# A change to a kernel

A Trainium2 kernel in raw Bass. Each change is traced through the code before it is run; then its result is given, and at the end why.

## The inputs

From the reference program:

~~~python
D_MODEL = 1024
BATCH = 1
SEQ = 512
DEPTH = 2
GRID_W = 64
CTX_LEN = 256
HEAD_DIM = 64
BLOCK = 128
EPS = 1e-6
ROPE_THETA = 10000.0
NEG_INF = -1e30
A_HEADS = 4
A_KV_HEADS = 2
WINDOW = 128
B_HEADS = 4
B_Q_RANK = 192
B_KV_RANK = 128
B_NOPE = 64
B_ROPE = 32
B_V = 64
C_HEADS = 4
C_QK = 32
C_V = 64
D_HEADS = 4
D_KV_HEADS = 2
N_EXPERTS = 16
CAPACITY_FACTOR = 2
D_EXPERT = 1024
A_COLS = A_HEADS * HEAD_DIM + 2 * A_KV_HEADS * HEAD_DIM
B_COLS = B_Q_RANK + B_KV_RANK + B_ROPE
C_COLS = 4 * C_HEADS * C_QK + C_HEADS * C_V
D_COLS = D_HEADS * HEAD_DIM + 2 * D_KV_HEADS * HEAD_DIM
IN_COLS = A_COLS + B_COLS + C_COLS + D_COLS
COL_SPLITS = (A_COLS, A_COLS + B_COLS, A_COLS + B_COLS + C_COLS)
MIX_WIDTH = A_HEADS * HEAD_DIM + B_HEADS * B_V + C_HEADS * C_V + D_HEADS * HEAD_DIM
kernel_name = "hybrid_parallel_heads_diffusion_block"
_drawn_inputs = setup_inputs
def setup_inputs(seed: int = 0) -> dict:
    key = jax.random.key(seed)
    ks = jax.random.split(key, 24)
    D, L = D_MODEL, DEPTH
    def nrm(i, shape, s):
        return jax.random.normal(ks[i], shape, jnp.float32) * s
    def gain(i, shape):
        return 1.0 + nrm(i, shape, 0.02)
    return {
        "x": nrm(0, (BATCH, SEQ, D), 1.0),
        "c": nrm(1, (BATCH, D), 1.0),
        "ctx": nrm(2, (BATCH, CTX_LEN, D), 1.0),
        "c_ctx": nrm(3, (D,), 1.0),
        "w_mod": nrm(4, (L, D, 6 * D), 0.5 * D ** -0.5),
        "b_mod": nrm(5, (L, 6 * D), 0.02),
        "g_attn": gain(6, (L, D)),
        "g_ffn": gain(7, (L, D)),
        "w_in": nrm(8, (L, D, IN_COLS), D ** -0.5),
        "a_sink": nrm(9, (L, A_HEADS), 0.5),
        "b_q_norm": gain(10, (L, B_Q_RANK)),
        "b_w_uq": nrm(11, (L, B_Q_RANK, B_HEADS * (B_NOPE + B_ROPE)), B_Q_RANK ** -0.5),
        "b_kv_norm": gain(12, (L, B_KV_RANK)),
        "b_w_ukv": nrm(13, (L, B_KV_RANK, B_HEADS * (B_NOPE + B_V)), B_KV_RANK ** -0.5),
        "c_lambda": nrm(14, (L, 4, C_QK), 0.1),
        "c_subln": gain(15, (L, C_V)),
        "d_q_norm": gain(16, (L, HEAD_DIM)),
        "d_k_norm": gain(17, (L, HEAD_DIM)),
        "w_out": nrm(18, (L, MIX_WIDTH, D), MIX_WIDTH ** -0.5),
        "w_router": nrm(19, (L, D, N_EXPERTS), D ** -0.5),
        "w_gate": nrm(20, (L, N_EXPERTS, D, D_EXPERT), D ** -0.5),
        "w_up": nrm(21, (L, N_EXPERTS, D, D_EXPERT), D ** -0.5),
        "w_down": nrm(22, (L, N_EXPERTS, D_EXPERT, D), D_EXPERT ** -0.5),
        "g_final": gain(23, (D,)),
    }
def setup_inputs(seed=0):
    import zlib
    import numpy as np
    out = dict(_drawn_inputs(seed))
    spreads = {}
    factors = {'g_attn': 8.0,
     'g_ffn': 5.832,
     'a_sink': 8.0,
     'b_q_norm': 8.0,
     'b_w_uq': 2.691,
     'b_kv_norm': 8.0,
     'c_lambda': 2.997,
     'c_subln': 8.0,
     'd_q_norm': 8.0,
     'd_k_norm': 8.0,
     'g_final': 2.905}
    for name, (base, spread) in spreads.items():
        noise = np.random.default_rng([zlib.crc32(name.encode()), seed]).standard_normal(out[name].shape)
        drawn = base * np.exp(spread * noise) if base else spread * noise
        out[name] = __import__('jax').numpy.asarray(drawn.astype(out[name].dtype))
    for name, factor in factors.items():
        out[name] = (out[name] * factor).astype(out[name].dtype)
    return out
~~~

## The kernel

This version passes the check below. Parts that the changes do not touch are left out, as marked.

~~~python
import math
from contextlib import ExitStack
import concourse.bass as bass
import numpy as np
from concourse import mybir
f32 = mybir.dt.float32
f32r = mybir.dt.float32r
u32 = mybir.dt.uint32
ALU = mybir.AluOpType
ACT = mybir.ActivationFunctionType
AX = mybir.AxisListType
P = 128
D, L = 1024, 2
KD = D // P
CTX, LAT = 256, 512
TC, TL = CTX // P, LAT // P
TT = TC + TL
# ... lines 18 to 31 left out
SECTIONS = [("B", 512, B_QR, 352), ("A", 0, 256, 512), ("C2", 1376, 0, 256), ("D", 1632, 256, 512),
# ... lines 33 to 98 left out
def norm_steps(plan):
    at = {pv // TURNS: n for n, (_, _, pv, _, _) in enumerate(plan) if pv is not None and pv % TURNS == 11}
    at[max(at)] = 1 + max(n for n, entry in enumerate(plan) if entry[4] is not None)
    return {n: i for i, n in at.items()}
def uses_act(sec, t):
    return not (SECTIONS[sec][0] == "C1" and t >= TC)
def uses_dve(sec, t):
    name = SECTIONS[sec][0]
    return name in ("B", "D") or (name in ("A", "C1") and t >= TC)
ACT_DONE = np.cumsum([uses_act(*s) for s in STEPS])
DVE_DONE = np.cumsum([uses_dve(*s) for s in STEPS])
def k_jobs(tau):
    out = []
    if 0 <= tau < NSTEP and SECTIONS[STEPS[tau][0]][0] in ("A", "C1", "D"):
        out.append(tau)
    if 0 <= tau - 2 < TT:
# ... lines 115 to 121 stand in the diff
MOD_T_AT = {2 + 3 * g + 2: g + 1 for g in range(MOD_FRONT - 1)}
MOD_ADD_AT = {2 + 3 * g + 1: g + 1 for g in range(MOD_FRONT - 1)}
MOD_SLOTS = 3
K_ORDER = [j for tau in range(NSTEP + 3) for j in k_jobs(tau)]
NSTAGE = 12
TURN_AT = {(8, 1): (0,), (8, 2): (1,), (9, 0): (2,), (9, 1): (3,), (9, 2): (4,), (10, 0): (5,), (10, 1): (6,), (10, 2): (7,)}
TURN_AT_2 = {(8, 0): (0,), (8, 1): (1,), (9, 0): (2, 3), (9, 1): (4,), (10, 0): (5,), (10, 1): (6, 7)}
SUMS_STORED_AT, SUMS_LOADED_AT = 6, (NQ - 1) * NSTAGE + 6
def last_order(l):
    return (2, 0, 1) if l == 0 else (0, 1)
def combine_jobs(tiles):
    return [(t, h) for t in tiles for h in range(2)]
# ... lines 134 to 139 left out
def jobs_through(plan, job):
    n = len(Q_PLACE)
    last = max(i for _, _, _, jobs, _ in plan for _, i, _ in jobs)
    for _, _, _, jobs, _ in plan + [(None, None, None, [("T", last, 0), ("O", last, 0), ("O", last, 1)], None)]:
# ... lines 144 to 147 left out
def backbone_program(nc, A, out):
    ctx = ExitStack()
    with ctx:
# ... lines 151 to 157 left out
        X = sb("X", TT * D)
        ident = sb("ident", P)
        iota = sb("iota", LAT)
        modrow = sb("modrow", L * 3 * 512)
# ... lines 162 to 188 left out
        AR = 38912
        arena_at = nc.sbuf_base
        ar = sb("arena", AR)
        assert nc.sbuf_base == arena_at + 4 * AR
        gtb = ar[:, AR - 2 * D:AR]
        def gate(n):
            a = AR - 2 * D + (n * 512 + D) % (2 * D)
# ... lines 196 to 206 left out
        KT, VV, QN = 0, 6144, 10752
# ... lines 208 to 216 left out
        RINGS = (FIRST_SLOTS, [(X, 0), (tables, 0)] + ARENA_SLOTS + [(ar, 35840), (modrow, 0)])
        OPEN = ({0: AFTER_SCORES, 2: AFTER_VALUES, 7: AFTER_LOGITS}, {0: AFTER_SCORES, 3: AFTER_VALUES, 8: AFTER_LOGITS})
        def ring(l, j, a=0, n=2048):
            t, at = RINGS[l][j % NSLOT[l]]
            return t[:, at + a:at + a + n]
        SW = (384, 256)
        NSLOT, TILES_AT = (11, 17), (22784, 26624)
        def places(l):
# ... lines 225 to 230 left out
            assert at <= TMP
# ... lines 232 to 235 left out
            assert at <= TMP
# ... lines 237 to 246 left out
        def normed_row(l, i):
            if i == len(TILES[l]) - 1:
                return ar[:, WOUT + (KD - 1) * D:WOUT + KD * D]
            old = view(modrow, 0, P, 0, (1536, 2), (1, 512)) if l == 0 else modrow[:, 0:D]
# ... lines 251 to 260 left out
        def bank(b, p0=0, n=P, col=0, w=512):
            t, c = BANKS[b]
            return t[p0:p0 + n, c + col:c + col + w]
# ... lines 264 to 270 left out
        s_mused, s_scm, s_mrow, s_mT, s_mcol = (sem(n) for n in (
# ... lines 272 to 278 left out
        s_out = sem("out_stored")
        s_fin = sem("final_ready")
        s_g = [sem(f"first_rows{i}") for i in range(3)]
        s_sum, s_addl, s_addc = sem("sums_moved"), sem("latent_rows_added"), sem("context_rows_added")
        s_xd, s_lgx, s_lgxc = sem("rows_stored"), sem("context_logits"), sem("context_logits_copied")
        def sems(l, names):
            return {n: sem(f"{n}_{l}") for n in names.split()}
        Z = [sems(l, "sq xn ht htev htevd proj pact pdve dsq bsq bt btev bs bsa bsd kn kpe kt "
                     "S nb P T PTa PTd O mj me gp ge ce") for l in range(L)]
        once = {n: sem(n) for n in "open want gd gt gtev rbp rb fg fgev yh yl wb wo lgev pe_ex prb at dup dupT ffn_done xready fxn_sq fxn xr lp st xt xtd lgp lgpc xp done silu prod hp Cn bn qs he y win0 win1 mixed Og xg cp".split()}
        for z in Z:
            z.update(once)
# ... lines 291 to 304 stand in the diff
            return 2 * ((l * TT + i) * 3 + n + 1)
        def hidden_tile(l, q, g):
            return l * NQ * (SW[0] // P) + q * (SW[l] // P) + g + 1
        def last_group(l, q, g):
            return last_order(l).index(g) if q == NQ - 1 else g
        def combine_index(l, q):
            return COMBINED[l].index(q)
        def split_tile(l, q, g):
            return l * len(COMBINED[0]) * (SW[0] // P) + combine_index(l, q) * (SW[l] // P) + last_group(l, q, g) + 1
        block = ctx.enter_context(nc.Block())
        PLANS = [attention_plan(list(range(TT))), attention_plan(list(range(TC, TT)))]
        TILES = [list(range(TT)), list(range(TC, TT))]
        NCONST = 4 + 4 * L
        rows = nc.dram_tensor("normed_rows", (NTOK, D), f32).ap()
        sums = nc.dram_tensor("summed_rows", (NTOK, D), f32).ap()
        FP = [places(l) for l in range(L)]
        def rounded(name, cols, at):
            return nc.alloc_sbuf_tensor_at(name, [P, cols], f32r, offset=arena_at + 4 * at)
# ... lines 323 to 329 stand in the diff
        gfin = modrow[:, 2048:2048 + D]
        @block.sync
        def _(sp):
            def load(dst, src, s, columns=False):
                sp.dma_start(dst, src, allow_slow_non_contiguous=columns).then_inc(s, 16)
            def mod_chunk(n):
                l, r, k = MOD_CHUNKS[n]
                w = A["w_mod"][l, k * P:(k + 1) * P, r * 2048:(r + 1) * 2048]
                if n < KD:
                    load(ar[:, M_RING + n * SLOT:M_RING + (n + 1) * SLOT], w, s_w[n])
                    return
                i = (n - KD) % MOD_SLOTS
                if n - KD >= MOD_SLOTS:
                    sp.wait_ge(s_mused, n - MOD_SLOTS + 1)
                elif i == 0:
                    sp.wait_ge(s_mused, 1)
                else:
                    sp.wait_ge(s_mused, KD) if i == 1 else sp.wait_ge(Z[0]["ht"], 2 * TT)
# ... lines 348 to 353 left out
            for g in range(PAIRS):
                src = A["ctx"][0, 0:2 * P, :] if g == 0 else A["x"][0, (g - 1) * 2 * P:g * 2 * P, :]
                load(X[:, 2 * g * D:(2 * g + 2) * D].rearrange("p (t d) -> p t d", t=2), src.rearrange("(t p) d -> p t d", p=P), s_xt[g])
            for n in range(KD):
                mod_chunk(n)
            mod_next = [KD]
# ... lines 360 to 370 left out
            for l in range(L):
                z = Z[l]
                def up_projections():
                    load(tables[0:96, WUQ:WUKV].rearrange("p (k n) -> p k n", k=2), A["b_w_uq"][l].rearrange("(k p) n -> p k n", p=96), z["wb"])
                    load(tables[:, WUKV:MASK], A["b_w_ukv"][l], z["wb"])
                def section_rows(sec, k0, k1):
                    _, c0, _, nc_ = SECTIONS[sec]
                    at = WIN + sec % 2 * 4096
                    load(ar[:, at + k0 * nc_:at + k1 * nc_].rearrange("p (k n) -> p k n", k=k1 - k0),
                         A["w_in"][l, k0 * P:k1 * P, c0:c0 + nc_].rearrange("(k p) n -> p k n", p=P), z[f"win{sec % 2}"])
                if l:
                    up_projections()
                    sp.wait_ge(z["done"], groups_done(l - 1, NQ - 1, 7, 2))
                    section_rows(0, 0, WIN_EARLY)
                    sp.wait_ge(z["yl"], split_tile(l - 1, NQ - 1, last_order(l - 1)[-1]))
# ... lines 386 to 392 stand in the diff
                        mod_chunk(n)
                        mod_next[0] += 1
                    if sec >= 2:
                        sp.wait_ge(z["proj"], (sec - 1) * TT)
                    if l == 0 or sec:
                        section_rows(sec, 0, KD)
                    if l == 0 and sec == 0:
# ... lines 400 to 406 stand in the diff
                sp.wait_ge(z["proj"], NSTEP)
                for k, w in ((0, A["w_out"][l, 0:256, :]), (6, A["w_out"][l, 768:1024, :])):
                    for b in range(2):
                        load(view(ar, 64 * b, 64, WOUT + k * D, (D, 2), (1, D)),
# ... lines 411 to 417 stand in the diff
                        sp.wait_ge(z["fgev"], 4 * L)
                    if l == 0 and j == NSLOT[l] - 1:
                        sp.wait_ge(s_xd, 16 * TT)
                    last = j - NSLOT[l]
                    if 0 <= last < FIRST[l]:
                        sp.wait_ge(s_mused, MOD_FRONT * KD + last + 1)
# ... lines 424 to 431 stand in the diff
                    if l == 0 and n == SUMS_STORED_AT * QUAD:
                        sp.wait_ge(z["xr"], TT)
                        sp.dma_start(sums.rearrange("(t p) d -> p t d", p=P), X[:, :].rearrange("p (t d) -> p t d", t=TT)).then_inc(s_sum, 16)
                    if l == 0 and n == SUMS_LOADED_AT * QUAD:
                        sp.wait_ge(s_addl, 16 * QUAD * (NQ - 1))
                        sp.wait_ge(s_addc, 16 * QUAD * (NQ - 1))
                        load(X[:, :].rearrange("p (t d) -> p t d", t=TT), sums.rearrange("(t p) d -> p t d", p=P), s_sum)
                    q, st, e = n // (NSTAGE * QUAD), n // QUAD % NSTAGE, n % QUAD
                    w, kq, slot = A[("w_gate", "w_up", "w_down")[st // 4]], st % 4, ring(l, j)
                    load(slot.rearrange("p (k n) -> p k n", k=2),
                         w[l, q * QUAD + e, kq * 256:(kq + 1) * 256, :].rearrange("(p k) n -> p k n", k=2), s_w[j % NSLOT[l]])
            sp.wait_ge(Z[L - 1]["fgev"], 4 * L)
# ... lines 444 to 450 left out
        def _(pool):
            nc.gpsimd.memset(modrow[:, :], 0.0).then_inc(s_bm0, 1)
# ... lines 453 to 460 left out
            for l in range(L):
# ... lines 462 to 479 left out
                def added(q):
# ... lines 481 to 483 left out
                    for e in range(QUAD):
                        g, p0 = e // 2, e % 2 * CAP_L
                        pool.wait_ge(z["y"], hidden_tile(l, q, g))
# ... lines 487 to 493 left out
                        pool.wait_ge(z["y"], hidden_tile(l, q, 2))
# ... lines 495 to 521 left out
        def _(pe):
# ... lines 523 to 534 left out
            def mod_mult(n):
# ... lines 536 to 545 left out
                        rhs = t[:, a:a + 512]
                    last = mm(bank(2, 32 * j, 32), scm[:, k * 32:(k + 1) * 32], rhs, k == 0, k == 7)
                last.then_inc(s_mused, 1)
            def mod_transpose(g, b=2):
                pe.wait_ge(s_mrow, g + 1)
                for t in range(4):
                    if g % 3:
                        row = view(modrow, 0, P, g * 512 + t // 2 * 256 + t % 2, (2, P))
                    else:
                        row = modrow[:, g * 512 + t * P:g * 512 + (t + 1) * P]
                    last = tr(bank(b, col=t * P, w=P), row)
                last.then_inc(s_mT, 1)
# ... lines 558 to 563 stand in the diff
                for c in range(4):
                    last = mm(bank(b, 32 * c, 32), scm[:, k * 32:(k + 1) * 32], ring(0, j, c * 512, 512), False, k == KD - 1)
                last.then_inc(s_mused, 1)
            for n in range(KD // 2):
                mod_mult(n)
            for l in range(L):
                z = Z[l]
                def gates(sec, sent, banks, which=range(4)):
                    for n in which:
                        s, jj = n // 2, n % 2
                        j = 2 * (sec % 2) + jj
                        mm(bank(banks[n]), view(ident, 0, P, 32 * j + s, (0, P)),
                           modrow[:, l * 1536 + sec // 2 * 512:l * 1536 + sec // 2 * 512 + 512]).then_inc(z[sent], 1)
# ... lines 577 to 587 left out
                if l == 0:
                    for n in range(KD // 2, KD):
                        mod_mult(n)
                    mod_transpose(0)
# ... lines 592 to 624 left out
                for tau in range(NSTEP + 4):
                    for t in EARLY.get(tau, ()) if l == 0 else ():
                        turned(t)
                    if tau < NSTEP:
                        sec, t = STEPS[tau]
                        _, _, nq, ncol = SECTIONS[sec]
# ... lines 631 to 641 left out
                        for k in range(KD):
# ... lines 643 to 646 left out
                            if l == 0 and k == 4 and tau in MOD_T_AT:
                                mod_transpose(MOD_T_AT[tau])
# ... lines 649 to 673 left out
                            pe.wait_ge(z["htev"], TT)
                            pe.wait_ge(z["htevd"], TT)
                        noq = l == L - 1 and b < TC
                        if not noq:
                            for j in range(2):
                                mm(bank(6, w=384), ar[0:96, CQT + j * P:CQT + (j + 1) * P], tables[0:96, WUQ + j * 384:WUQ + (j + 1) * 384],
                                   j == 0, j == 1)
                        mm(bank(7), ar[:, CKVT:CKVT + P], tables[:, WUKV:MASK]).then_inc(z["bs"], 1)
                    if tau == NSTEP:
                        pe.wait_ge(z["pact"], int(ACT_DONE[NSTEP - TT - 1]))
                        pe.wait_ge(z["pdve"], int(DVE_DONE[NSTEP - TT - 1]))
                        pe.wait_ge(z["bsd"], TT)
# ... lines 686 to 691 stand in the diff
                        name = SECTIONS[sec][0]
                        pe.wait_ge(z["kn"], n + 1)
                        if n >= 2:
                            pe.wait_ge(z["kt"], n - 1)
                        kb = KN + n % 2 * 384
                        if name == "B":
                            for h in range(4):
                                last = tr(bank(3 + n % 2, 0, 96, h * P, P), ar[:, kb + h * 96:kb + (h + 1) * 96])
                        else:
                            for h in range(2 if name == "C1" else 1):
                                last = tr(bank(3 + n % 2, col=h * P, w=P), ar[:, kb + h * P:kb + h * P + P])
                        last.then_inc(z["kpe"], 1)
# ... lines 704 to 716 left out
                def turn_rows(n, h):
# ... lines 718 to 724 left out
                    for x in range(4):
                        k = 4 * h + x
                        last = tr(bank(c % 3, col=x * P, w=P), view(X, 0, P, tiles[n] * D + k // 2 * 256 + k % 2, (2, P)))
# ... lines 728 to 756 left out
                for step, (s, v, pv, jobs, ahead) in enumerate(PLANS[l]):
# ... lines 758 to 782 left out
                    if v is not None:
# ... lines 784 to 793 left out
                        for n, (_, at) in enumerate(places_of(tiles[i], LAST_SLOT[u])):
# ... lines 795 to 797 left out
                    if pv is not None:
# ... lines 799 to 801 left out
                        kt = [k for k, _ in places_of(tiles[i], LAST_SLOT[u])]
                        if pv >= 4 and (u % 4 == 0 if 8 <= u < 12 else u % 4 == 1):
                            pe.wait_ge(z["Og"], 4 * (l * TT + i) + u // 4)
                        if 8 <= u < 12:
                            for n, k in enumerate(kt):
                                a, b = PT[pv % 3] + n * P, VV + k * 768 + VCOL[u]
                                last = mm(psO[:, u % 4 * P:(u % 4 + 1) * P], ar[:, a:a + P], ar[:, b:b + P], n == 0, n == len(kt) - 1)
                            last.then_inc(z["O"], 1)
                        elif u % 2:
                            for n, k in enumerate(kt):
                                for h in range(2):
                                    a, b = PT[(pv - 1 + h) % 3] + n * P, VV + k * 768 + VCOL[u] + 64 * h
# ... lines 814 to 821 left out
                            pe.wait_ge(z["S"], len(tiles) * SLOTS)
# ... lines 823 to 843 left out
                early_logits(4, lat_tiles)
                turn_rows(n_tiles - 1, 0)
                turn_rows(n_tiles - 1, 1)
                if ctx_tiles:
                    by_token(ctx_tiles)
                by_token(lat_tiles).then_inc(z["lp"], 1)
                last_logits(0)
                last_logits(1)
                pe.wait_ge(z["prb"], 2 * l + 1)
                affinities(tl[:-1])
                pe.wait_ge(z["lp"], 2 * l + 2)
                pe.sem_inc(z["open"], 1)
# ... lines 856 to 873 stand in the diff
                NX = W // P
                CJ = combine_jobs(tl)
                turns = TURN_AT if wc else TURN_AT_2
                stl_r, yh_r, yl_r = STLR[l], YHR[l], YLR[l]
                free = {b: None for b in range(8)}
                def take(b):
                    if free[b]:
                        pe.wait_ge(*free[b])
                def turn_tokens(q, x):
                    b = 6 + x % 2
                    take(b)
                    pe.wait_ge(z["xg"], 16 * (l * (NQ - 1) * (SW[0] // P) + NX * q))
                    for i in range(NX):
                        last = tr(bank(b, col=i * P, w=P), features(F["XG"] + i * D, x))
                    last.then_inc(z["gp"], 1)
                    free[b] = (z["ge"], KD * q - 4 + x + 1)
                def turn_hidden(q, g):
                    pe.wait_ge(z["prod"], hidden_tile(l, q, g))
                    for b in range(2):
                        take(6 + b)
                        for c in range(4):
# ... lines 895 to 905 stand in the diff
                            pe.wait_ge(z["yl"], split_tile(l, q, groups[-1]))
                        for g in groups:
                            a = 2 * LAT + t * P if g == 2 else g * LAT + (t - TC) * P
                            mm(bank(b), stl_r[:, a:a + P], view(yh_r, 0, P, 4 * h * W + g * P, (W, 4), (1, P)), g == groups[0], False)
                            r = g * D + h * 512
# ... lines 911 to 916 stand in the diff
                    if st == 0 and q == 0:
                        pe.wait_ge(z["ge"], g + 1)
                        pe.wait_ge(z["gd"], 4 * l + g + 1)
                    elif st == 0:
                        pe.wait_ge(z["y"], hidden_tile(l, q - 1, g))
                        pe.wait_ge(z["ge"], KD * (q + 1) - 4)
                    elif q == 0 and m == 0 and g == 0:
                        pe.wait_ge(z["ge"], kq + 1)
                        pe.wait_ge(z["gd"], 4 * l + kq + 1)
                    elif st == 4:
                        pe.wait_ge(z["silu"], hidden_tile(l, q, g))
                    elif st == 8:
                        pe.wait_ge(z["he"], 2 * hidden_tile(l, q, g))
# ... lines 930 to 937 left out
                    for h in range(2):
                        for k in range(2):
                            for e in experts:
                                a = src + (2 * kq + k) * W + col + e * n
                                r = ring(l, FIRST[l] + (q * NSTAGE + st) * QUAD + e, k * D + h * 512, 512)
# ... lines 943 to 945 left out
                for i in range(NX):
                    pe.wait_ge(s_g[i], 16 * (l + 1))
                    for x in range(KD):
# ... lines 949 to 951 left out
                        if i == NX - 1:
# ... lines 953 to 955 left out
                for q in range(NQ):
                    for st in range(NSTAGE):
                        for g in last_order(l) if (q, st) == (NQ - 1, NSTAGE - 1) else range(NX):
# ... lines 959 to 963 left out
                            if st == 7 and g == NX - 1:
# ... lines 965 to 975 left out
        def _(act):
            def a_(o, i, f=ACT.Copy, **kw):
                return nc.scalar.activation(o, i, f, **kw)
# ... lines 979 to 984 left out
            load(vec[V_BKV:V_BKV + L, :], A["b_kv_norm"], s_vec)
            load(vecq, A["b_q_norm"].rearrange("l (k p) -> (l k) p", p=96), s_vec)
            load(ident[:, :], A["ident"], s_vec)
            for t in range(TT):
                act.wait_ge(s_xt[t // 2], 16)
                if t:
                    act.wait_ge(Z[0]["sq"], t)
                a_(ar[:, JUNK:JUNK + D], X[:, t * D:(t + 1) * D], ACT.Square, accum_out=ss[:, t:t + 1]).then_inc(Z[0]["sq"], 1)
            act.wait_ge(s_vt, 1)
            a_(sc[:, :], bank(0, w=2 * KD), ACT.Silu).then_inc(s_silu, 1)
            act.wait_ge(s_bm0, 1)
            for j in range(4):
# ... lines 997 to 1002 stand in the diff
                mj = 0
                def job(kind, i, r):
                    nonlocal mj
                    t = tiles[i]
                    mj += 1
                    if kind == "O":
                        return
                    if kind == "Q" and i == 0 and r == 0:
                        act.wait_ge(z["proj"], NSTEP)
                    act.wait_ge(z["mj"], mj)
                    b = (7, 6, 5, 7)[r] if kind == "Q" and i == 0 else 7
                    qt = QT + i % 2 * QTILES * P
# ... lines 1015 to 1021 left out
                    last.then_inc(z["me"], 1)
                def modulated_low(t):
                    if t == 0:
                        act.wait_ge(s_eff, 1 + l)
                    act.wait_ge(z["ht"], 2 * t + 1)
                    s = 0 if t >= TC else 1
                    for k in range(4):
                        h = HT0 + k * NTOK + t * P
                        last = a_(ar[:, h:h + P], bank(4 + 2 * (t % 2), col=k * P, w=P), ACT.Identity,
                                  scale=eff[:, l * 32 + s * 8 + k:l * 32 + s * 8 + k + 1],
                                  bias=modcol[:, l * 96 + s * 8 + k:l * 96 + s * 8 + k + 1])
                    last.then_inc(z["htev"], 1)
# ... lines 1034 to 1039 stand in the diff
                            a_(lam[:, k * 8 + 2:k * 8 + 4], lam[:, k * 8:k * 8 + 2], ACT.Exp).then_inc(s_lamx, 1)
                    if tau < NSTEP and uses_act(*STEPS[tau]):
                        sec, t = STEPS[tau]
                        name = SECTIONS[sec][0]
                        b = tau % PBANKS[l]
                        noq = l == L - 1 and t < TC
                        act.wait_ge(z["proj"], tau + 1)
                        v = VV + t * 768
                        if name == "B":
                            if t:
                                act.wait_ge(z["bsq"], 2 * t if l == 0 else 2 * t - min(t, TC))
                            if not noq:
                                a_(ar[:, JUNK:JUNK + B_QR], bank(b, w=B_QR), ACT.Square, accum_out=ss[:, 6:7]).then_inc(z["bsq"], 1)
                            a_(ar[:, JUNK + 256:JUNK + 384], bank(b, col=B_QR, w=B_KVR), ACT.Square,
# ... lines 1054 to 1081 left out
                        else:
# ... lines 1083 to 1086 left out
                            a_(ar[:, SQ + q0:SQ + 384], bank(b, col=q0, w=384 - q0), ACT.Square).then_inc(z["dsq"], 1)
# ... lines 1088 to 1101 left out
                    if 0 <= b < TT:
# ... lines 1103 to 1107 left out
                        a_(view(ar, 0, P, VV + b * 768 + 128, (64, 4), (1, 64)), bankv(7, 0, P, 64, (128, 4), (1, 64))).then_inc(z["bsa"], 1)
# ... lines 1109 to 1129 left out
                def squares(i):
# ... lines 1131 to 1134 left out
                    a_(ar[:, PB:PB + D], X[:, t * D:(t + 1) * D], ACT.Square, accum_out=ss[:, t:t + 1]).then_inc(z["fxn_sq"], 1)
                def store_rows(i):
                    t = tiles[i]
                    a = normed_row(l, i)
                    a_(a, X[:, t * D:(t + 1) * D], ACT.Identity, scale=rn[:, t:t + 1]).then_inc(z["xr"], 1)
# ... lines 1140 to 1183 left out
                F, W = FP[l], SW[l]
# ... lines 1185 to 1192 left out
                act.wait_ge(z["O"], len(tl) * TURNS)
                act.wait_ge(z["fxn"], 2 * l + 1)
                for n in range(len(tl) - 1):
                    store_rows(n)
                turned_rows(len(tl) - 1)
                squares(len(tl) - 1)
                exponents(0)
                act.wait_ge(z["fxn"], 2 * (l + 1))
                store_rows(len(tl) - 1)
                exponents(1)
                for n in range(4):
                    act.wait_ge(z["fg"], 4 * l + n + 1)
# ... lines 1205 to 1213 stand in the diff
                def modulated(x, b):
                    a = F["XST"] + x * W
                    k = l * 32 + 16 + x
                    m = l * 96 + 48 + x
                    if wc:
                        a_(ar[:, a + 256:a + 384], bank(b, col=256, w=P), ACT.Identity, scale=eff[:, k + 8:k + 9],
                           bias=modcol[:, m + 8:m + 9])
                    a_(ar[:, a:a + 256], bank(b, w=256), ACT.Identity, scale=eff[:, k:k + 1],
                       bias=modcol[:, m:m + 1]).then_inc(z["ge"], 1)
                for x in range(0, KD, 2):
                    act.wait_ge(z["gp"], x + 1)
                    modulated(x, x)
                for q in range(NQ):
                    for g in range(NX):
# ... lines 1228 to 1238 left out
                    for x in range(KD if q < NQ - 1 else 0):
                        act.wait_ge(z["gp"], KD * (q + 1) + x + 1)
                        modulated(x, 6 + x % 2)
                    for g in (last_order(l) if q == NQ - 1 else range(NX)) if q in COMBINED[l] else ():
                        act.wait_ge(z["y"], hidden_tile(l, q, last_group(l, q, g)))
                        for h in range(2):
                            a = F["HID"] + g * D + h * 512
                            last = a_(view(YHR[l], 0, P, 4 * h * W + g * P, (W, 4), (1, P)), view(ar, 0, P, a, (P, 4), (1, P)))
                        last.then_inc(z["yh"], 1)
                done = Z[l + 1]["sq"] if l < L - 1 else s_fin0
                for n, t in enumerate(tl):
                    act.wait_ge(z["ce"], combine_index(l, NQ - 1) * NC + 2 * (n + 1))
                    if n:
                        act.wait_ge(done, n)
                    c = t if l < L - 1 else n
                    a_(ar[:, VV:VV + D], X[:, t * D:(t + 1) * D], ACT.Square,
                       accum_out=ss[:, c:c + 1]).then_inc(done, 1)
        @block.vector
        def _(dve):
            chain = [0]
            powers = [0]
            V = nc.vector
            def link(ins):
                chain[0] += 1
                ins.then_inc(s_dve, 1)
                dve.wait_ge(s_dve, chain[0])
            def rsqrt_begin(sums, n, count):
                link(V.tensor_scalar(pw[:, 0:n], sums, 1.0 / count, EPS, ALU.mult, ALU.add))
                powers[0] += 1
                dve.sem_inc(s_pin, 1)
            def rsqrt_end(n, out=None):
# ... lines 1270 to 1287 left out
            def lambdas():
                for l in range(L):
                    for j in range(2):
# ... lines 1291 to 1293 left out
                        link(V.reduce_sum(lam[:, l * 8 + j:l * 8 + j + 1], ar[:, a:a + 32], axis=AX.X))
# ... lines 1295 to 1309 left out
            def mod_rows(g):
                dve.wait_ge(s_bm, 16 * 8)
                dve.wait_ge(s_mused, KD * (g + 1))
                V.tensor_tensor(modrow[:, g * 512:(g + 1) * 512], modrow[:, g * 512:(g + 1) * 512], bank(2),
                                ALU.add).then_inc(s_mrow, 1)
            def mod_columns(g, b=2):
                l, r = divmod(g, 3)
                dve.wait_ge(s_mT, g + 1)
                for s in range(2):
                    last = V.tensor_copy(view(modcol, 0, P, l * 96 + 2 * r * 16 + s * 8, (16, 2), (4, 2), (1, 4)),
                                         bankv(b, 0, P, s, (64, 2), (32, 2), (P, 4)))
                last.then_inc(s_mcol, 1)
                if r != 1:
                    f = r // 2
                    dve.wait_ge(s_mcol, g + 1)
                    link(V.scalar_tensor_tensor(view(eff, 0, P, l * 32 + f * 16, (8, 2), (1, 8)),
                                                view(modcol, 0, P, l * 96 + (1 + 3 * f) * 16, (8, 2), (1, 8)), 1.0,
                                                view(gcol, 0, P, (f * L + l) * 8, (0, 2), (1, 8)), ALU.add, ALU.mult))
                    if f == 0:
                        dve.sem_inc(s_eff, 1)
# ... lines 1330 to 1342 left out
            for l in range(L):
# ... lines 1344 to 1353 left out
                for g in range(PAIRS):
# ... lines 1355 to 1359 left out
                    for t in (2 * g, 2 * g + 1):
                        V.tensor_scalar(ar[:, XN + t * D:XN + (t + 1) * D], X[:, t * D:(t + 1) * D], pwr[:, t % 2:t % 2 + 1], None,
                                        ALU.mult).then_inc(z["xn"], 1)
                if l == 0:
                    mod_rows(0)
                    mod_columns(0)
                for tau in range(NSTEP + 4):
                    for t in EVACS.get(tau, ()):
                        if l == 0 or t >= PAIRS - 1:
                            modulated_high(t)
                    if l == 0 and tau == TC:
                        dve.wait_ge(s_const, 16 * NCONST)
                    if l == 0 and tau == LAM_AT[0]:
                        lambdas()
                    if l == 0 and tau == LAM_AT[2]:
                        mixing()
                    if l == 0 and tau in MOD_ADD_AT:
# ... lines 1377 to 1382 stand in the diff
                        b, lt = tau % PBANKS[l], t - TC
                        noq = l == L - 1 and t < TC
                        dve.wait_ge(z["proj"], tau + 1)
                        if name == "A":
                            dve.wait_ge(z["pact"], int(ACT_DONE[tau]))
                        def src(col, *dims, b=b):
                            return bankv(b, 0, P, col, *dims)
                        if name == "B":
                            dve.wait_ge(z["bsq"], 2 * (t + 1) if l == 0 else 2 * (t + 1) - min(t + 1, TC))
                            if not noq:
                                link(V.tensor_scalar(ss[:, 8:9], ss[:, 6:7], B_KVR / B_QR, None, ALU.mult))
                            else:
# ... lines 1395 to 1410 left out
                        else:
# ... lines 1412 to 1415 left out
                            if name == "D":
# ... lines 1417 to 1421 left out
                                link(V.tensor_reduce(ss[:, 10 + hq:16], view(ar, 0, P, SQ + q0, (64, 6 - hq), (1, 64)), AX.X, ALU.add))
# ... lines 1423 to 1476 left out
                def job(kind, i, r):
# ... lines 1478 to 1480 left out
                    if kind == "O":
# ... lines 1482 to 1485 left out
                        V.tensor_tensor(X[:, x:x + 512], X[:, x:x + 512], bank(b), ALU.add).then_inc(z["me"], 1)
# ... lines 1487 to 1506 left out
                def norm_begin(i):
                    dve.wait_ge(z["Og"], 4 * (l * TT + i) + 3)
                    link(V.tensor_tensor(tmp[:, 0:256], ar[:, OS:OS + 256], ar[:, OS:OS + 256], ALU.mult))
                    link(V.tensor_reduce(ss[:, 8:12], view(ar, 0, P, TMP, (64, 4), (1, 64)), AX.X, ALU.add))
# ... lines 1511 to 1602 left out
                def probabilities(n):
# ... lines 1604 to 1614 left out
                    link(V.tensor_reduce(tmp[:, 0:nt], p, AX.X, ALU.max))
# ... lines 1616 to 1618 left out
                    link(V.tensor_reduce(tmp[:, 8:8 + nt], p, AX.X, ALU.add))
# ... lines 1620 to 1655 left out
                for n, dst in enumerate((LI, LG)):
# ... lines 1657 to 1665 left out
                    for j in range(2):
                        last = V.tensor_copy(view(dst, 64 * j, 64, 0, (1, 8)), bankv(4 + n, 64 * j, 64, j, (2, 8)))
                    if n == 0:
                        link(last)
                        V.tensor_scalar(LIU[:, 0:8], LI[:, 0:8], float(CTX), None, ALU.add).then_inc(z["want"], 1)
                    if l == 0:
                        for j in range(4):
                            last = V.tensor_copy(view(dst, 32 * j, 32, 8, (1, 4)), bankv(4 + n, 32 * j, 32, 32 + j, (4, 4)))
                        if n == 0:
                            link(last)
                            V.tensor_copy(LIU[:, 8:12], LI[:, 8:12]).then_inc(z["want"], 1)
                            V.tensor_scalar(idx[0:CAP_L, 0:NE], bank(4, 0, CAP_L, 0, NE), float(CTX), None, ALU.add)
# ... lines 1678 to 1684 stand in the diff
                wc = l == 0
                W = SW[l]
                NX = W // P
                CJ = combine_jobs(tl)
                HID, HIDT = F["HID"], F["HIDT"]
                stl_r, yh_r, yl_r = STLR[l], YHR[l], YLR[l]
                def selection(q):
                    for pr in range(2):
                        last = V.tensor_scalar(stl_r[:, pr * LAT:(pr + 1) * LAT], iota[:, :], LI[:, q * 2 + pr:q * 2 + pr + 1],
                                               None, ALU.is_equal)
                    if wc:
                        last = V.tensor_scalar(stl_r[:, 2 * LAT:2 * LAT + CTX], iota[:, 0:CTX], LI[:, q + 8:q + 9], None, ALU.is_equal)
                    last.then_inc(z["st"], 1)
                def combined(q, which=range(len(CJ))):
                    for n in which:
# ... lines 1700 to 1702 left out
                        V.tensor_tensor(X[:, a:a + 512], X[:, a:a + 512], bank(combine_bank(q, n)), ALU.add).then_inc(z["ce"], 1)
                def gated(q, g):
                    dve.wait_ge(z["done"], groups_done(l, q, 7, g))
                    dve.wait_ge(z["silu"], hidden_tile(l, q, g))
# ... lines 1707 to 1710 left out
                def hidden(q, g):
                    for b in range(2):
                        dve.wait_ge(z["hp"], 2 * hidden_tile(l, q, g) - 1 + b)
# ... lines 1714 to 1739 left out
                for q in range(NQ):
# ... lines 1741 to 1752 left out
                    for g in last_order(l) if q == NQ - 1 else range(NX):
# ... lines 1754 to 1768 left out
            def final_rows(t):
                V.scalar_tensor_tensor(ar[:, FIN + t * D:FIN + (t + 1) * D], X[:, (TC + t) * D:(TC + t + 1) * D],
# ... lines 1771 to 1786 left out
    before = np.where(col[None, :] >= col[:, None], 0.0, NEG)
    after = np.where(col[None, :] <= col[:, None], 0.0, NEG)
# ... lines 1789 to 1820 left out
~~~

## The check

Each version is built for the chip and then run in the instruction-level simulator with its race detector on. The run must end, and the outputs must be finite and agree with the reference within bounds. A version can fail by a data race, a semaphore race, a deadlock, NaN or inf, wrong values, a read of memory that it has not written, or a refusal by the build. The simulator fills memory that was never written with NaN and refuses most reads of bytes that still belong to an earlier tile.

## Change 1, to the kernel above

~~~diff
--- before.py
+++ after.py
@@ -115,7 +115,9 @@
         out.append(tau - 2)
     return out
 MOD_FRONT = 4
-MOD_LATE = (3 * L - MOD_FRONT) * KD
+MOD_LATE, MOD_LAST = KD, KD
+assert (MOD_FRONT * KD + MOD_LATE + MOD_LAST) == 3 * L * KD
+LAST_MOD_AT = {"turn": 13, "columns": 14}
 MOD_CHUNKS = [(l, r, k) for l in range(L) for r in range(3) for k in range(KD)]
 MOD_AT = {(2 + 3 * g + i // 4, 2 * (i % 4) + 1): KD + g * KD + i for g in range(MOD_FRONT - 1) for i in range(KD)}
 MOD_STEP = {n: at for at, n in MOD_AT.items()}
@@ -291,14 +293,14 @@
         s_w = [sem(f"ring_slot{i}") for i in range(max(NSLOT))]
         MOD_FILLS = [MOD_FRONT if i < KD else 0 for i in range(max(NSLOT))]
         NLOAD = NQ * NSTAGE * QUAD
-        FIRST = (MOD_LATE, 0)
+        FIRST, LAST = (MOD_LATE, 0), (MOD_LAST, 0)
         def slot_filled(l, j):
             j += FIRST[l]
             i = j % NSLOT[l]
-            earlier = MOD_FILLS[i] + sum(i < NSLOT[k] and (FIRST[k] + NLOAD - 1 - i) // NSLOT[k] + 1 for k in range(l))
+            earlier = MOD_FILLS[i] + sum(i < NSLOT[k] and (FIRST[k] + NLOAD + LAST[k] - 1 - i) // NSLOT[k] + 1 for k in range(l))
             return s_w[i], 16 * (earlier + j // NSLOT[l] + 1)
         def late_bank(g):
-            return 7 - (g - MOD_FRONT)
+            return 7 if g == MOD_FRONT else 3
         def groups_done(l, q, st, g):
             return l * NQ * NSTAGE * (SW[0] // P) + (q * NSTAGE + st) * (SW[l] // P) + g + 1
         def exchanged_through(l, i, n):
@@ -323,7 +325,7 @@
         STLR = [rounded(f"selection{l}", 2 * LAT + (0 if l else CTX), FP[l]["STL"]) for l in range(L)]
         YHR = [rounded(f"output_high{l}", SW[l] // P * D, FP[l]["YH"]) for l in range(L)]
         YLR = [rounded(f"output_low{l}", SW[l] // P * D, FP[l]["YL"]) for l in range(L)]
-        COMBINE_BANKS = ((6, 7), (6, 7, 4, 5, 0, 1, 2, 3))
+        COMBINE_BANKS = ((6, 7), (6, 7, 4, 5, 0, 1, 2))
         def combine_bank(q, n):
             banks = COMBINE_BANKS[q == NQ - 1]
             return banks[n % len(banks)]
@@ -386,7 +388,7 @@
                     section_rows(0, WIN_EARLY, KD)
                     sp.wait_ge(Z[l - 1]["ffn_done"], l)
                 for sec in range(len(SECTIONS)):
-                    while l == 0 and mod_next[0] < len(MOD_CHUNKS) - MOD_LATE:
+                    while l == 0 and mod_next[0] < MOD_FRONT * KD:
                         n = mod_next[0]
                         if sec < 2 or (n - MOD_SLOTS >= KD and MOD_STEP[n - MOD_SLOTS][0] >= (sec - 1) * TT):
                             break
@@ -400,7 +402,7 @@
                         up_projections()
                         constants()
                 if l == 0:
-                    assert mod_next[0] == len(MOD_CHUNKS) - MOD_LATE
+                    assert mod_next[0] == MOD_FRONT * KD
                     for k in range(L):
                         load(wrt[:, k * P:(k + 1) * P].rearrange("p (q c) -> p q c", q=KD // 2),
                              A["w_router"][k].rearrange("(q p k) e -> p q (k e)", p=P, k=2), s_x)
@@ -411,7 +413,7 @@
                              w[128 * b:128 * b + 128, :].rearrange("(a p) n -> p a n", p=64), z["wo"])
                 load(ar[:, WOUT + 2 * D:WOUT + 6 * D].rearrange("p (k n) -> p k n", k=4),
                      A["w_out"][l, 256:768, :].rearrange("(k p) n -> p k n", p=P), z["wo"])
-                for j in range(FIRST[l] + NLOAD):
+                for j in range(FIRST[l] + NLOAD + LAST[l]):
                     if j in OPEN[l]:
                         sp.wait_ge(z["open"], 3 * l + OPEN[l][j])
                     if l and j == NSLOT[l] - 2:
@@ -424,8 +426,8 @@
                     elif last >= 0:
                         st, e = divmod(last - FIRST[l], QUAD)
                         sp.wait_ge(z["done"], groups_done(l, 0, st, 2 if l == 0 else e // 2))
-                    if j < FIRST[l]:
-                        _, r, k = MOD_CHUNKS[MOD_FRONT * KD + j]
+                    if j < FIRST[l] or j >= FIRST[l] + NLOAD:
+                        _, r, k = MOD_CHUNKS[MOD_FRONT * KD + (j if j < FIRST[l] else j - NLOAD)]
                         load(ring(l, j), A["w_mod"][L - 1, k * P:(k + 1) * P, r * 2048:(r + 1) * 2048], s_w[j % NSLOT[l]])
                         continue
                     n = j - FIRST[l]
@@ -558,6 +560,8 @@
             def late_mod(n):
                 j, g, k = n - MOD_FRONT * KD, n // KD, n % KD
                 b = late_bank(g)
+                if j >= FIRST[0]:
+                    j += NLOAD
                 pe.wait_ge(*slot_filled(0, j - FIRST[0]))
                 if k == 0:
                     mm(bank(b), ident[:, :], modrow[:, g * 512:(g + 1) * 512], True, False)
@@ -686,6 +690,10 @@
                         pe.wait_ge(z["bsa"], TT)
                         for r in range(3):
                             job("Q", 0, r)
+                    if l and tau == 3:
+                        pe.wait_ge(s_mrow, 3 * L)
+                    if l and tau == LAST_MOD_AT["turn"]:
+                        mod_transpose(MOD_FRONT + 1, 5)
                     for i in k_jobs(tau - 1):
                         n = K_ORDER.index(i)
                         sec, t = STEPS[i]
@@ -856,18 +864,18 @@
                 pe.wait_ge(z["prb"], 2 * l + 2)
                 affinities(tl[-1:])
                 gates(5, "fg", (0, 1, 2, 3))
-                late = range(MOD_FRONT * KD, len(MOD_CHUNKS)) if l == 0 else ()
-                for n in late[:8]:
+                late = range(MOD_FRONT * KD, (MOD_FRONT + 1) * KD) if l == 0 else ()
+                for n in late[:6]:
                     late_mod(n)
                 pe.wait_ge(z["fgev"], 4 * l + 4)
                 for n in range(2):
                     if n and l == 0:
-                        late_mod(late[8])
+                        late_mod(late[6])
                     pe.wait_ge(z["dup"], 2 * l + n + 1)
                     tr(bank(4 + n, 0, P, 0, 48), ar[0:48, F["DUP"] + n * P:F["DUP"] + n * P + P], 48).then_inc(z["dupT"], 1)
-                for n in late[9:]:
+                for n in late[7:]:
                     late_mod(n)
-                for g in range(MOD_FRONT, 3 * L) if l == 0 else ():
+                for g in (MOD_FRONT,) if l == 0 else ():
                     mod_transpose(g, late_bank(g))
                 wc = l == 0
                 W = SW[l]
@@ -895,11 +903,16 @@
                             last = tr(bank(6 + b, col=c * P, w=P), features(F["HID"] + g * D, 4 * b + c))
                         last.then_inc(z["hp"], 1)
                         free[6 + b] = (z["he"], 2 * hidden_tile(l, q, g) - 1 + b)
+                last_late = range((MOD_FRONT + 1) * KD, len(MOD_CHUNKS))
                 def combine(q):
                     c = combine_index(l, q)
                     pe.wait_ge(z["st"], l * len(COMBINED[0]) + c + 1)
                     for n, (t, h) in enumerate(CJ):
                         b = combine_bank(q, n)
+                        if l == 0 and n == 2 * TC:
+                            pe.wait_ge(z["y"], hidden_tile(l, q, NX - 1))
+                            for m in last_late[:4]:
+                                late_mod(m)
                         take(b)
                         groups = [2] if t < TC else [0, 1]
                         if h == 0:
@@ -911,6 +924,8 @@
                             last = mm(bank(b), stl_r[:, a:a + P], yl_r[:, r:r + 512], False, g == groups[-1])
                         last.then_inc(z["cp"], 1)
                         free[b] = (z["ce"], c * len(CJ) + n + 1)
+                    for m in last_late[4:] if l == 0 else ():
+                        late_mod(m)
                 def group(q, st, g):
                     m, kq = divmod(st, 4)
                     src = F["HIDT"] if m == 2 else F["XST"]
@@ -997,6 +1012,9 @@
                 for s in range(2):
                     load(view(modrow, 32 * j + s, 1, 0, (1536, L), (512, 3), (1, 512)),
                          A["b_mod"].rearrange("l (r j n) -> j l r n", r=3, j=4)[j:j + 1], s_bm)
+            def modulation_row(g):
+                act.wait_ge(s_mused, KD * (g + 1))
+                a_(modrow[:, g * 512:(g + 1) * 512], bank(late_bank(g))).then_inc(s_mrow, 1)
             for l in range(L):
                 z = Z[l]
                 tiles = TILES[l]
@@ -1034,6 +1052,8 @@
                 for tau in range(NSTEP + 4):
                     for t in EVACS.get(tau, ()):
                         modulated_low(t)
+                    if l and tau == 2:
+                        modulation_row(MOD_FRONT + 1)
                     if l == 0 and tau == LAM_AT[1]:
                         act.wait_ge(s_lamx, 1)
                         for k in range(L):
@@ -1205,9 +1225,8 @@
                     if n == 2:
                         act.wait_ge(s_xd, 16 * (l * TT + len(tl)))
                     a_(gate(n), bank(n)).then_inc(z["fgev"], 1)
-                for g in range(MOD_FRONT, 3 * L) if l == 0 else ():
-                    act.wait_ge(s_mused, KD * (g + 1))
-                    a_(modrow[:, g * 512:(g + 1) * 512], bank(late_bank(g))).then_inc(s_mrow, 1)
+                if l == 0:
+                    modulation_row(MOD_FRONT)
                 wc = l == 0
                 NX = W // P
                 NC = 2 * len(tl)
@@ -1377,6 +1396,8 @@
                         mod_rows(MOD_ADD_AT[tau])
                     if l == 0 and tau in MOD_T_AT:
                         mod_columns(MOD_T_AT[tau])
+                    if l and tau == LAST_MOD_AT["columns"]:
+                        mod_columns(MOD_FRONT + 1, 5)
                     if tau < NSTEP and uses_dve(*STEPS[tau]):
                         sec, t = STEPS[tau]
                         name = SECTIONS[sec][0]
@@ -1678,7 +1699,7 @@
                             link(V.tensor_copy(idx[0:CAP_C, NE:2 * NE], bank(4, 0, CAP_C, 32, NE)))
                     if n:
                         link(last)
-                for g in range(MOD_FRONT, 3 * L) if l == 0 else ():
+                for g in (MOD_FRONT,) if l == 0 else ():
                     mod_columns(g, late_bank(g))
                     dve.wait_ge(s_mcol, g + 1)
                 dve.sem_inc(z["lgev"], 1)
~~~

### Trace

1. Hunks in order.
- Constants: `MOD_LATE, MOD_LAST = KD, KD` and `LAST_MOD_AT` splits the 16 late `w_mod` chunks 8/8.
- `FIRST, LAST = (8, 0), (8, 0)`; `slot_filled` counts LAST in earlier fills; `late_bank` gives 7 for g=4 and 3 for g=5.
- `COMBINE_BANKS` loses bank 3 in the last quarter.
- SP: the front loop is bounded by 32 chunks, the ring loop runs to 208, and the last eight trips load `w_mod`.
- PE `late_mod` shifts j by NLOAD. In layer 1 there is a wait on `s_mrow` at tau 3 and a transpose of g=5 into bank 5 at tau 13.
- PE late chunks after the logits are only 32..39. Chunks 40..47 move into `combine`, four before the latent jobs and four after them.
- ACT: `modulation_row(g)`, g=4 in layer 0 and g=5 at layer 1, tau 2.
- DVE: `mod_columns(5, 5)` at layer 1, tau 14; only g=4 in layer 0.

2. Counts. `3 * L * KD` is 48 = 32+8+8, so the assertion holds. The ring indices give NLOAD = 4·12·4 = 192. Previously there were 16+192 = 208 ring loads in layer 0; now 8+192+8 = 208. For n=40, j=8, then 200, and `slot_filled(0, 192)` adds FIRST back to 200: slot 200 % 11 = 2, fill 18+1 within the layer. n=47 gives j=207, slot 9. For layer 1 the earlier sum uses 8+192+8-1, the same 207 as before. SP loads `MOD_CHUNKS[32 + j - 192]`: j=200 gives 40, j=207 gives 47. The indices agree.

3. Can SP stall? j=200: `last` = 189, minus 8 is 181, stage 45, waits `done` 45·3+3 = 138. j=203 gives 184, stage 46. j=207 gives 188, stage 47, `done` 144. The layer-0 total is 144. All these groups precede the last combine in PE's program as far as the printed loop shows, so each load is released. A middle load, j=19, has `last`=8, so `done` of stage 0; j=18 has `last`=7 and waits `s_mused` 40, which chunk 39 supplies before the expert groups. No cycle appears.

4. Is `combine` in layer 0 called once? Its new calls have no test of q. `COMBINED` is defined in omitted lines. SP reloads X from `sums` only at `SUMS_LOADED_AT`, in the last quarter, after `s_addl` and `s_addc` reach `16 * QUAD * (NQ - 1)`: quarters 0 to 2 go through DRAM. That fits a single combined quarter, so late chunks are consumed once.

5. Bank 3. The last groups in order are 2, 0, 1. `pe.wait_ge(z["y"], hidden_tile(l, q, NX - 1))` is 3·3+2+1 = 12, every output tile evacuated. Then late_mod(40) writes bank 3. The twelve combine jobs use 6,7,4,5,0,1,2,6,7,4,5,0, never 3. Context jobs n=0..3 keep their earlier banks. In layer 1, ACT waits `s_mused` 48 and copies bank 3; PE waits `s_mrow` 6 at tau 3, before the first K job, since B's tile 0 enters at `k_jobs(2)`. The projection bank count `PBANKS[1]` is omitted. K-transposes in bank 3 are closed by that wait.

6. Group g=5 data. The row goes to `modrow` columns 2560..3071. `normed_row` for layer 0 uses 0..511 and 1536..2047, and the layer-1 ring slot uses 0..2047, so neither overlaps. `gfin` covers 2048..3071; its load is in omitted lines. `gates(5, "fg")` of layer 1 reads 1536+1024 = 2560 after PE's wait on `s_mrow`. Transpose at tau 13, columns at tau 14 with `s_mT` 6; the layer-1 FFN is the consumer, later. The ACT copy PSUM to SBUF in fp32 is legal.

7. Who else touches the ring slots while chunks 40..47 are live? Before, no ring slot held live data once the last expert group was done. Now slots 2..9 hold `w_mod` until PE reads them: slots 2..5 between combine jobs 3 and 4, slots 6..9 after job 11. ACT's last block of the layer is unchanged:
`act.wait_ge(z["ce"], combine_index(l, NQ - 1) * NC + 2 * (n + 1))` then `a_(ar[:, VV:VV + D], X[:, t * D:(t + 1) * D], ACT.Square, ...)`.
`VV` is 6144, so it writes arena columns 6144..7167. For n=0 it needs only `ce` 2, that is jobs 0 and 1 added.

8. Is there a slot over 6144..7167? `FIRST_SLOTS` is in omitted lines. What is printed: the layer-0 ring has 11 slots of 2048, 22528 columns, and `TILES_AT[0]` is 22784, where the FFN tiles seem to begin, leaving 256 spare. Layer 1 likewise has 13 `ARENA_SLOTS`, 26624 = `TILES_AT[1]`. The layer-0 slots cannot be in `tables` (layer 1's `up_projections()` loads it without a wait), nor X (reloaded and combined), nor `modrow` (live). Eleven slots packed below 22784 cannot avoid a 1024-column range. The array VV is live until the values are done, so its slot should open at `AFTER_VALUES` (2 on) or later, index 2..10; eight of those nine indices hold late chunks.

9. Does anything order the two? ACT's write of VV follows `ce` 2. PE's read of slots 2..5 follows job 3, `y` 12 and the ring semaphore. No printed line makes ACT wait for `s_mused` above 40 before the squares: `modulation_row(5)` with `s_mused` 48 comes at layer 1 tau 2, after them. So the square can overwrite weights while or before PE reads them. For slots 6..9 even `ce` 12 comes from DVE after jobs that precede late_mod(44), so it does not cover those reads either. The Trainium skill's big picture says engines run independently unless a semaphore stands between them, and that unsynchronised access to one memory is a hazard.

10. SP has the same kind of exposure: `section_rows(0, 0, WIN_EARLY)` waits only for `done` of stage 7, and the rest for `yl` of the last tile, both reached without chunks 40..47 being consumed. WIN's address is omitted, so this stays possible. DVE's layer-1 `xn` writes to XN are likewise not tied to `s_mused` by a printed line; XN is omitted too.

11. Remaining places: bank 5 at tau 13 follows the earlier PE wait `btev` of TT, and job Q with r=2 follows `pdve` at NSTEP. Increments of `s_mrow` and `s_mT` stay in order g=0..5, since each is followed by its consumer before the next.

12. Weighing: counts, banks and the SP loop close. The exposed access is ACT's junk square at VV against the late `w_mod` chunks in ring slots, with no semaphore between; the slot table is unseen, but the space figures leave it little room elsewhere. The detector is expected to report this as a data race before any comparison of values.

Verdict before the run: it fails with a data race (chance of passing: 21 in 100).

### Result

The version failed with a data race.

~~~text
RaceCondition: Single-core race (core 0)
WRITE(arena) without proper synchronization with prior op READ(arena) which is PE instruction #3660, but this WRITE is only synchronized with PE instructions through #3654.
Prior Instruction I-6408 :  PE Matmult out=[dt.float32@psS1_set+512:[[1024, 32], [1, 512]]] in=[dt.float32@arena_set+6144:[[38912, 128], [1, 512]], dt.float32@scm_set:[[256, 128], [1, 32]]] start_tensor_calc=False stop_tensor_calc=False tile_size=(128, 32) tile_position=(0, 0) 
Current Instruction I-11196 : ACT Activation wait:S[ce_0]>=2 out=[dt.float32@arena_set+6144:[[38912, 128], [1, 1024]], dt.float32@ss_set:[[16, 128], [1, 1]]] in=[dt.float32@X_set:[[6144, 128], [1, 1024]], 0, 1, 0] func=ActivationFunctionType.Square  update:S[sq_1]++1
~~~

## Trying a fix

Steps 7 to 9 found it: ACT I-11196, released by `ce_0` >= 2, writes arena 6144..7167 while PE I-6408 (#3660; synchronised only through #3654) reads `w_mod` there into bank 3. ACT needs `s_mused` 48 before its squares; SP needs it before `section_rows`, step 10's likely twin.

~~~diff
--- before.py
+++ after.py
@@ -384,4 +384,5 @@
                     up_projections()
                     sp.wait_ge(z["done"], groups_done(l - 1, NQ - 1, 7, 2))
+                    sp.wait_ge(s_mused, 3 * L * KD)
                     section_rows(0, 0, WIN_EARLY)
                     sp.wait_ge(z["yl"], split_tile(l - 1, NQ - 1, last_order(l - 1)[-1]))
@@ -1266,4 +1267,6 @@
                         last.then_inc(z["yh"], 1)
                 done = Z[l + 1]["sq"] if l < L - 1 else s_fin0
+                if l == 0:
+                    act.wait_ge(s_mused, 3 * L * KD)
                 for n, t in enumerate(tl):
                     act.wait_ge(z["ce"], combine_index(l, NQ - 1) * NC + 2 * (n + 1))
~~~

`s_mused` reaches 48 only after chunk 47 is consumed, so both writers follow every late read, and DVE's `xn` rows likely follow through `sq`. PE reaches chunk 47 with loads SP has already issued and sums DVE adds, neither behind the new waits, so no cycle appears. What remains is a fault hidden behind the first: the omitted `PBANKS[1]` against bank 3, bank 5 at tau 13, or an omitted Pool or DVE write into the ring. Chance of passing: 80 in 100.

The patched version passed the check.

The run confirms that the reported race is gone; the patched version was not run on a chip. It cures the fault but adds more order than the reported pair needs. The try says "ACT needs `s_mused` 48"; 41 covers chunk 40, the chunk in the raced columns. Waiting for 48 gives up the overlap of the first squares with the later combine jobs. Whether writes that follow the squares, such as DVE's `xn` rows, need 48 rests on left-out lines, and no run tried 41. SP's wait rests on `WIN`'s left-out address; no run tested it alone, so its need is not proven.

## Why change 1 failed

The rule that decides is that engines are ordered only by semaphores, which is the Trainium skill's (the big picture). `ce` counts DVE's additions, so the count for jobs 0 and 1 says nothing of a PE read issued after job 3.

Before the change PE used all 16 late chunks ahead of the first expert group, so no ring data was live there once the last expert group was done. A chip could be harmed: squares could replace modulation weights before PE reads them (not run).

The trace in hindsight. Step 9 decided it, with steps 7 and 8, and all three hold for the raced pair. Recounted: 200 % 11 = 2, 207 % 11 = 9, the `done` values 138 and 144, and `y` 12 all hold. Step 8 inferred the slot from space, since `FIRST_SLOTS` is left out; the message bears it out for chunk 40. No message concerns slots 6..9, so step 9's remark on them adds no shown pair. Step 10's doubt on `section_rows` stays open, since the patched version puts a wait before it; its doubt on `xn` rests on left-out lines too, and those writes likely follow ACT's wait through `sq`.

To carry over. When loads into a ring are moved past the point where its slots used to be dead, check that every write into the ring's columns, including unchanged ones such as a junk output kept for its `accum_out`, is ordered after the new last reader, by its own wait or through others.
